# A change to a kernel

A Trainium2 kernel in Tile for eight cores. Each change is traced through the code before it is run; then its result is given, and at the end why.

## The inputs

From the reference program:

~~~python
D_MODEL = 2048
BATCH = 1
SEQ = 512
DEPTH = 1
POOL_WIDTH = D_MODEL // 2
POOL_WINDOWS = (2, 4, 8, 16)
POOL_GROUPS = len(POOL_WINDOWS)
POOL_GROUP_DIM = POOL_WIDTH // POOL_GROUPS
SB_HEAD_DIM = 128
SB_HEADS = (D_MODEL // 2) // SB_HEAD_DIM
SB_WIDTH = SB_HEADS * SB_HEAD_DIM
N_BRANCHES = 2
IN_WIDTH = POOL_WIDTH + 3 * SB_WIDTH + N_BRANCHES * D_MODEL
D_FF = 4 * D_MODEL
Q_BLOCK = 128
N_MOD = 6
EPS = 1e-6
kernel_name = "hybrid_pool_stickbreak_gated_block"
_drawn_inputs = setup_float32
def setup_float32(seed: int = 0) -> dict:
    key = jax.random.key(0)
    ks = jax.random.split(key, 20)
    f32 = jnp.float32
    L = DEPTH
    def nrm(k, shape, fan_in, gain=1.0):
        return jax.random.normal(k, shape, f32) * (gain * fan_in ** -0.5)
    return {
        "x": jax.random.normal(ks[0], (BATCH, SEQ, D_MODEL), f32),
        "c": jax.random.normal(ks[1], (BATCH, D_MODEL), f32),
        "w_ada": nrm(ks[2], (L, D_MODEL, N_MOD * D_MODEL), D_MODEL, 0.5),
        "b_ada": 0.02 * jax.random.normal(ks[3], (L, N_MOD * D_MODEL), f32),
        "norm1_w": 1.0 + 0.05 * jax.random.normal(ks[4], (L, D_MODEL), f32),
        "w_in": nrm(ks[5], (L, D_MODEL, IN_WIDTH), D_MODEL),
        "q_norm_w": 1.0 + 0.05 * jax.random.normal(ks[6], (L, SB_HEAD_DIM), f32),
        "k_norm_w": 1.0 + 0.05 * jax.random.normal(ks[7], (L, SB_HEAD_DIM), f32),
        "w_pool": nrm(ks[8], (L, POOL_GROUPS, POOL_GROUP_DIM, POOL_GROUP_DIM), POOL_GROUP_DIM),
        "pool_scale": 1.0 + 0.1 * jax.random.normal(ks[9], (L, POOL_WIDTH), f32),
        "w_a_up": nrm(ks[10], (L, POOL_WIDTH, D_MODEL), POOL_WIDTH),
        "w_b_up": nrm(ks[11], (L, SB_WIDTH, D_MODEL), SB_WIDTH),
        "w_o": nrm(ks[12], (L, D_MODEL, D_MODEL), D_MODEL),
        "norm2_w": 1.0 + 0.05 * jax.random.normal(ks[13], (L, D_MODEL), f32),
        "w_ff1": nrm(ks[14], (L, D_MODEL, D_FF), D_MODEL),
        "w_ff2": nrm(ks[15], (L, D_FF, D_MODEL), D_FF),
    }
def setup_float32(seed=0):
    import zlib
    import numpy as np
    out = dict(_drawn_inputs(seed))
    spreads = {}
    factors = {'norm1_w': 5.35, 'q_norm_w': 8.0, 'k_norm_w': 8.0, 'pool_scale': 3.803, 'norm2_w': 8.0}
    for name, (base, spread) in spreads.items():
        noise = np.random.default_rng([zlib.crc32(name.encode()), seed]).standard_normal(out[name].shape)
        drawn = base * np.exp(spread * noise) if base else spread * noise
        out[name] = __import__('jax').numpy.asarray(drawn.astype(out[name].dtype))
    for name, factor in factors.items():
        out[name] = (out[name] * factor).astype(out[name].dtype)
    return out
def setup_inputs():
    return {k: jnp.asarray(v).astype(jnp.bfloat16) for k, v in setup_float32(0).items()}
~~~

## The kernel

This version passes the check below.

~~~python
import numpy as np
import concourse.bass as bass
from concourse import mybir
BF = mybir.dt.bfloat16
F32 = mybir.dt.float32
A = mybir.AluOpType
AF = mybir.ActivationFunctionType
ET = mybir.EngineType
GROUPS = [list(range(8))]
CORES = ("core_a", "core_b", "hbm")
EPS = 1e-6
DEPTH = 4
def input_shard_spec():
    return {
        "x": (None, CORES, None),
        "w_ff1": (None, None, CORES),
        "w_ff2": (None, CORES, None),
        "w_a_up": (None, None, CORES),
        "w_b_up": (None, None, CORES),
        "w_o": (None, None, CORES),
        "norm2_w": (None, CORES),
    }
def kernel(tc, ins, outs):
    nc = tc.nc
    out = outs[0]
    x, c, w_ada, b_ada, w_in = (ins[k] for k in ("x", "c", "w_ada", "b_ada", "w_in"))
    table = np.zeros((4, 24), np.float32)
    for g, w in enumerate((2, 4, 8, 16)):
        table[g, :16] = 1.0 / np.minimum(np.arange(16) + 1, w)
        table[g, 16:21] = [1.0 / w, 1.0, g >= 1, g >= 2, g >= 3]
    pool_table = nc.inline_tensor(table, name="pool_table")
    const = tc.sbuf_pool(name="const", bufs=1)
    work = tc.sbuf_pool(name="work", bufs=2)
    wts = tc.sbuf_pool(name="wts", bufs=1)
    psum = tc.psum_pool(name="psum", bufs=8)
    SYNC = mybir.DependencyInfo(mybir.DependencyClass.Sync, mybir.DependencyReason.DATA)
    def collective(dsts, stream, sems=1):
        return tc.collective(replica_groups=GROUPS, shared_outs=dsts, sems=sems, stream=stream)
    def send(cc, i, dst, src, repeat=None, rearrange=None):
        inc = cc.remote_dma_broadcast_einops(dst, src, remote_sem=cc.sems[i], repeat=repeat, rearrange=rearrange)
        cc.wait_inc(cc.sems[i], inc, acquire=[dst])
    def exchange(dst, src, stream, repeat=None, rearrange=None):
        with collective([dst], stream) as cc:
            send(cc, 0, dst, src, repeat, rearrange)
    bulk = []
    def load(dst, src, after=None):
        inst = nc.sync.dma_start(out=dst, in_=src)
        if after is not None:
            tc.add_manual_dep(inst.ins, after.ins.name, SYNC, reason="hold a prefetch back")
        if len(bulk) >= DEPTH:
            tc.add_manual_dep(inst.ins, bulk[-DEPTH].ins.name, SYNC, reason="bound the DMA queue")
        bulk.append(inst)
        return inst
    order = tc.manual_schedule(engines={ET.PE, ET.Activation, ET.DVE, ET.SP})
    with const as cp, work as wk, wts as wp, psum as pp, order:
        def bank(shape=(128, 512), dt=F32, name="mm"):
            return pp.tile(list(shape), dt, name=name, tag="mm")
        c_row = cp.tile([16, 128], BF, name="c_row")
        xs = wk.tile([128, 1024], BF, name="xs", tag="t2", bufs=7)
        nc.scalar.dma_start(out=xs[64:128, :], in_=x[0, :, 1024:2048])
        nc.sync.dma_start(out=xs[0:64, :], in_=x[0, :, 0:1024])
        nc.scalar.dma_start(out=c_row[:], in_=c[0, :].rearrange("(k p) -> k p", p=128))
        sm_a = cp.tile([28, 128], BF, name="sm_a")
        sm_b = cp.tile([12, 128], BF, name="sm_b")
        nc.scalar.preload_act_table_set("sigmoid_and_others")
        pid = nc.sync.partition_id()
        ada_off = pid * 256 + (pid // 4) * 1024
        def load_ada(off, after=None, t=None):
            t = t if t is not None else wp.tile([128, 16, 256], BF, name="ada", tag="w8", bufs=4)
            src = w_ada[0, :, bass.ds(off, 256)].rearrange("(k p) c -> p k c", p=128)
            for s in range(0, 16, 4):
                load(t[:, s : s + 4], src[:, s : s + 4], after)
                after = None
            return t
        ada_a = load_ada(ada_off)
        ident = cp.tile([128, 128], BF, name="ident")
        ones = cp.tile([128, 128], BF, name="ones")
        ones8 = cp.tile([8, 128], F32, name="ones8")
        onesf = cp.tile([128, 128], F32, name="onesf")
        negtri = cp.tile([128, 128], BF, name="negtri")
        comb = cp.tile([128, 64], F32, name="comb")
        comb2 = cp.tile([128, 64], F32, name="comb2")
        zer = cp.tile([128, 128], BF, name="zer")
        eps1 = cp.tile([128, 1], F32, name="eps1")
        one1 = cp.tile([128, 1], F32, name="one1")
        nc.vector.memset(ones[:], 1.0)
        wsrc = wk.tile([128, 512], BF, name="wsrc", tag="t1", bufs=5)
        nc.vector.memset(wsrc[:], 0.0)
        nc.vector.memset(onesf[:], 1.0)
        nc.vector.memset(one1[:], 1.0)
        nc.vector.memset(eps1[:], EPS)
        nc.vector.memset(zer[:], 0.0)
        nc.vector.memset(ones8[:], 1.0)
        nc.gpsimd.affine_select(out=ident[:], in_=ones[:], pattern=[[-1, 128]], compare_op=A.is_equal, fill=0.0, base=0, channel_multiplier=1)
        nc.gpsimd.affine_select(out=comb[:], in_=onesf[:, 0:64], pattern=[[-1, 64]], compare_op=A.is_equal, fill=0.0, base=0, channel_multiplier=1)
        nc.gpsimd.affine_select(out=comb2[:], in_=onesf[:, 0:64], pattern=[[-1, 64]], compare_op=A.is_equal, fill=0.0, base=-64, channel_multiplier=1)
        nc.gpsimd.affine_select(out=negtri[:], in_=zer[:], pattern=[[-1, 128]], compare_op=A.is_gt, fill=-30000.0, base=0, channel_multiplier=1)
        nc.vector.tensor_add(comb[:], comb[:], comb2[:])
        ps_warm = bank(name="ps_warm")
        def warm_pe(n):
            for _ in range(n):
                nc.tensor.matmul(ps_warm[:], lhsT=ones[:], rhs=wsrc[:], start=True, stop=True)
        ps_c = bank((128, 16), BF, name="ps_c")
        nc.tensor.transpose(ps_c[:], c_row[:], ident[0:16, 0:16])
        sig_c = cp.tile([128, 16], F32, name="sig_c")
        nc.scalar.activation(sig_c[:], ps_c[:], AF.Sigmoid)
        cT = cp.tile([128, 16], BF, name="cT")
        nc.vector.tensor_tensor(cT[:], ps_c[:], sig_c[:], A.mult)
        sq_x = wk.tile([128, 1024], BF, name="sq_x", tag="t2", bufs=7)
        ss_x = cp.tile([128, 1], F32, name="ss_x")
        nc.scalar.activation(sq_x[:], xs[:], AF.Square, accum_out=ss_x[:])
        nc.scalar.preload_act_table_set("natural_log_exp_and_others")
        dg = cp.tile([128, 64], F32, name="dg")
        nc.vector.tensor_scalar(dg[:], comb[:], ss_x[:], None, A.mult)
        ps_x = bank((128, 8, 128), BF, name="ps_x")
        for b in range(8):
            nc.tensor.transpose(ps_x[:, b, :], xs[:, b * 128 : b * 128 + 128], ident[:])
        ps_r = bank((128, 64), F32, name="ps_r")
        nc.tensor.matmul(ps_r[:], lhsT=onesf[:], rhs=dg[:], start=True, stop=True)
        warm_pe(4)
        rx = cp.tile([128, 64], F32, name="rx")
        nc.scalar.activation(rx[:], ps_r[:], AF.Ln, bias=eps1[:], scale=1.0 / 2048)
        nc.scalar.activation(rx[:], rx[:], AF.Exp, scale=-0.5)
        nc.scalar.dma_start(out=sm_a[0:16, :], in_=ins["norm1_w"][0, :].rearrange("(k p) -> k p", p=128))
        mine = cp.tile([128, 16, 64], BF, name="mine")
        def make_mine(i):
            h, b = divmod(4 * i, 8)
            return nc.vector.tensor_tensor(
                mine[:, 4 * i : 4 * i + 4, :], ps_x[:, b : b + 4, h * 64 : h * 64 + 64],
                rx[:].unsqueeze(1).broadcast_to([128, 4, 64]), A.mult,
            )
        evx2 = [wp.tile([128, 2, 8, 4, 64], BF, name="evx%d" % i, tag="big8", bufs=5) for i in range(2)]
        evx = [evx2[i // 2][:, i % 2] for i in range(4)]
        evs = [cp.tile([128, 8, 2], F32, name="evs%d" % h) for h in range(2)]
        w_qkvu = wp.tile([128, 16, 4, 128], BF, name="w_qkvu", tag="w16", bufs=4)
        def load_q(k, after=None):
            src = w_in[0, k * 128 : k * 128 + 128, 0:4096].rearrange("p (j n c) -> p j n c", j=4, c=128)
            load(w_qkvu[:, k], src[:, :, bass.ds(pid, 1), :].rearrange("p j n c -> p j (n c)"), after)
        def gemv(wt, name):
            ps = bank((128, 2), F32, name="ps_" + name)
            for b in range(2):
                for k in range(16):
                    nc.tensor.matmul(
                        ps[:, b : b + 1], lhsT=wt[:, k, b * 128 : b * 128 + 128], rhs=cT[:, k : k + 1],
                        start=k == 0, stop=k == 15,
                    )
            return ps
        sTa = cp.tile([128, 28], F32, name="sTa")
        hT = wp.tile([128, 16, 512], BF, name="hT", tag="h16", bufs=1)
        ps4 = [bank(name="ps_p%d" % j) for j in range(4)]
        g1s = []
        def modulate(k):
            h, b = divmod(k, 8)
            src = evx[k // 4][:, :, k % 4, :]
            dst = hT[:, k, :].rearrange("p (r t) -> p r t", r=8)
            sh = evs[h][:, 0:4, :].rearrange("p r b -> p (r b)")
            if k % 2 == 0:
                nc.vector.tensor_scalar(dst, src, g1s[h][:, b : b + 1], sh[:, b : b + 1], A.mult, A.add)
            else:
                nc.scalar.activation(dst, src, AF.Identity, bias=sh[:, b : b + 1], scale=g1s[h][:, b : b + 1])
        def project(k):
            for j in range(4):
                nc.tensor.matmul(ps4[j][:], lhsT=w_qkvu[:, k, j, :], rhs=hT[:, k, :], start=k == 0, stop=k == 15)
        with collective(evx + [t[:] for t in evs], "x", sems=6) as cc:
            def send_x(i):
                send(cc, i, evx[i], mine[:, 4 * i : 4 * i + 4, :], repeat="R p k t -> S p R k t")
            def mod_piece(h, wt):
                ps = gemv(wt, "ada%d" % h)
                m = cp.tile([128, 2], F32, name="m%d" % h)
                inst = nc.vector.tensor_add(m[:], ps[:], sTa[:, 16 + 2 * h : 18 + 2 * h])
                send(cc, 4 + h, evs[h][:], m[:], repeat="R p b -> S p R b")
                g1 = cp.tile([128, 8], F32, name="g1%d" % h)
                nc.vector.scalar_tensor_tensor(
                    g1[:], evs[h][:, 4:8, :].rearrange("p r b -> p (r b)"), 1.0, sTa[:, 8 * h : 8 * h + 8], A.add, A.mult
                )
                g1s.append(g1)
                return inst
            nc.sync.dma_start(out=sm_a[16:18, :], in_=b_ada[0, bass.ds(ada_off, 256)].rearrange("(k p) -> k p", p=128))
            load_q(0)
            load_q(1)
            first = make_mine(0)
            send_x(0)
            make_mine(1)
            send_x(1)
            nc.sync.dma_start(
                out=sm_a[18:20, :], in_=b_ada[0, bass.ds(ada_off + 1024, 256)].rearrange("(k p) -> k p", p=128)
            )
            load_q(2, first)
            load_q(3)
            ps_sa = bank((128, 20), BF, name="ps_sa")
            nc.tensor.transpose(ps_sa[:], sm_a[0:20, :], ident[0:20, 0:20])
            nc.vector.tensor_copy(sTa[:, 0:20], ps_sa[:])
            got = mod_piece(0, ada_a)
            warm_pe(8)
            ada_b = load_ada(ada_off + 1024, got)
            for k in range(4, 8):
                load_q(k)
            for k in range(4):
                modulate(k)
            make_mine(2)
            send_x(2)
            for k in range(4):
                project(k)
            for k in range(4, 8):
                modulate(k)
            make_mine(3)
            send_x(3)
            for k in range(8, 16):
                load_q(k)
            for k in range(4, 6):
                project(k)
            mod_piece(1, ada_b)
            for k in range(6, 8):
                project(k)
            for k in range(8, 16):
                modulate(k)
            for k in range(8, 16):
                project(k)
        ps_u, ps_q, ps_k, ps_v = ps4
        nc.scalar.dma_start(out=sm_b[0:8, :], in_=ins["pool_scale"][0, :].rearrange("(k p) -> k p", p=128))
        nc.scalar.dma_start(out=sm_b[8:9, :], in_=ins["q_norm_w"][:, :])
        nc.scalar.dma_start(out=sm_b[9:10, :], in_=ins["k_norm_w"][:, :])
        nc.scalar.dma_start(out=sm_b[10:12, :], in_=ins["norm2_w"][0, :].rearrange("(k p) -> k p", p=128))
        xraw = wk.tile([128, 16, 64], BF, name="xraw", tag="t2", bufs=7)
        for h in range(2):
            nc.scalar.copy(xraw[:, h * 8 : h * 8 + 8, :], ps_x[:, :, h * 64 : h * 64 + 64])
        xoT = cp.tile([128, 8, 2, 64], BF, name="xoT")
        exchange(xoT[:], xraw[:], "r", rearrange="R p (S b) t -> S p R b t")
        ptab = cp.tile([128, 24], F32, name="ptab")
        nc.sync.dma_start(out=ptab[:], in_=pool_table[bass.ds(pid // 2, 1), :].broadcast_to([128, 24]))
        for j in range(4):
            nc.sync.dma_start(
                out=sm_a[20 + 2 * j : 22 + 2 * j, :],
                in_=b_ada[0, bass.ds(pid * 256 + (2 + j) * 2048, 256)].rearrange("(k p) -> k p", p=128),
            )
        w_gate = wp.tile([128, 16, 2, 256], BF, name="w_gate", tag="w16", bufs=4)
        for j in range(2):
            src = w_in[0, :, bass.ds(pid * 256 + 4096 + j * 2048, 256)].rearrange("(k p) c -> p k c", p=128)
            for k in range(0, 16, 4):
                load(w_gate[:, k : k + 4, j, :], src[:, k : k + 4])
        wpool = wp.tile([128, 4, 2, 256], BF, name="wpool")
        for g in range(0, 4, 2):
            load(wpool[:, g : g + 2], ins["w_pool"][0, g : g + 2].rearrange("g (b p) e -> p g b e", p=128))
        w_up = wp.tile([128, 2, 8, 256], BF, name="w_up", tag="w8", bufs=4)
        for j, nm in enumerate(("w_a_up", "w_b_up")):
            src = ins[nm][0].rearrange("(k p) c -> p k c", p=128)
            for k in range(0, 8, 4):
                load(w_up[:, j, k : k + 4], src[:, k : k + 4])
        ada_rest = {}
        w_gen = wp.tile([128, 2, 16, 256], BF, name="w_gen", tag="w16", bufs=4)
        ada_rest[1] = load_ada(pid * 256 + 3 * 2048, t=w_gen[:, 0])
        ada_rest[0] = load_ada(pid * 256 + 2 * 2048)
        w_o = wp.tile([128, 16, 256], BF, name="w_o", tag="w8", bufs=4)
        src = ins["w_o"][0].rearrange("(k p) c -> p k c", p=128)
        for k in range(0, 16, 4):
            load(w_o[:, k : k + 4], src[:, k : k + 4])
        ada_rest[2] = load_ada(pid * 256 + 4 * 2048)
        w_ff1 = [wp.tile([128, 8, 1024], BF, name="w_ff1", tag="w16", bufs=4) for _ in range(2)]
        src = ins["w_ff1"][0].rearrange("(k p) c -> p k c", p=128)
        for mh in range(2):
            for k in list(range(0, 16, 2)):
                load(
                    w_ff1[k // 8][:, k % 8 : k % 8 + 2, mh * 512 : mh * 512 + 512],
                    src[:, k : k + 2, mh * 512 : mh * 512 + 512],
                )
        ada_rest[3] = load_ada(pid * 256 + 5 * 2048, t=w_gen[:, 1])
        gates = wp.tile([128, 4, 512], F32, name="gates", tag="big8", bufs=5)
        ps_gate = {}
        def gate_mm(j, k0, k1):
            if k0 == 0:
                ps_gate[j] = bank(name="ps_g")
            for kb in range(k0, k1):
                nc.tensor.matmul(
                    ps_gate[j][:], lhsT=w_gate[:, kb, j // 2, (j % 2) * 128 : (j % 2) * 128 + 128], rhs=hT[:, kb, :],
                    start=kb == 0, stop=kb == 15,
                )
        def gate_out(j):
            nc.vector.tensor_copy(gates[:, j, :], ps_gate[j][:])
        ub = [wk.tile([128, 528], F32, name="u%d" % j, tag="t2", bufs=7) for j in range(3)]
        for t in ub:
            nc.gpsimd.memset(t[:, 0:16], 0.0)
        sqs = []
        for ps in (ps_q, ps_k):
            sq = wk.tile([128, 512], BF, name="sq_qk", tag="t1", bufs=5)
            nc.scalar.activation(sq[:], ps[:], AF.Square)
            sqs.append(sq)
        nc.vector.tensor_copy(ub[0][:, 16:528], ps_u[:])
        vT = wk.tile([128, 512], BF, name="vT", tag="t1", bufs=5)
        nc.vector.tensor_copy(vT[:], ps_v[:])
        cur = [ub[0], ub[1]]
        pooled = cp.tile([128, 512], BF, name="pooled")
        def pool_step(j):
            d = 1 << j
            nc.vector.scalar_tensor_tensor(
                cur[1][:, 16:528], cur[0][:, 16 - d : 528 - d], ptab[:, 17 + j : 18 + j], cur[0][:, 16:528],
                A.mult, A.add,
            )
            cur[:] = [cur[1], ub[2] if j % 2 == 0 else ub[1]]
        def pool_end():
            nc.vector.scalar_tensor_tensor(
                pooled[:, 16:512], cur[0][:, 32:528], ptab[:, 16:17], ub[0][:, 32:528], A.mult, A.subtract
            )
            nc.vector.tensor_tensor(cur[0][:, 16:32], cur[0][:, 16:32], ptab[:, 0:16], A.mult)
            nc.vector.tensor_tensor(pooled[:, 0:16], cur[0][:, 16:32], ub[0][:, 16:32], A.subtract)
        pool_step(0)
        pool_step(1)
        gate_mm(0, 0, 5)
        rs = []
        for sq in sqs:
            ps_ss = bank(name="ps_ss")
            nc.tensor.matmul(ps_ss[:], lhsT=ones[:], rhs=sq[:], start=True, stop=True)
            r = wk.tile([128, 512], F32, name="r_qk", tag="t2", bufs=7)
            nc.scalar.activation(r[:], ps_ss[:], AF.Ln, bias=eps1[:], scale=1.0 / 128)
            nc.scalar.activation(r[:], r[:], AF.Exp, scale=-0.5)
            rs.append(r)
        ps_sb = bank((128, 12), BF, name="ps_sb")
        nc.tensor.transpose(ps_sb[:], sm_b[:], ident[0:12, 0:12])
        sTb = cp.tile([128, 12], F32, name="sTb")
        nc.vector.tensor_copy(sTb[:], ps_sb[:])
        ps_sc = bank((128, 28), BF, name="ps_sc")
        nc.tensor.transpose(ps_sc[:], sm_a[:], ident[0:28, 0:28])
        nc.vector.tensor_copy(sTa[:, 20:28], ps_sc[:, 20:28])
        wq = cp.tile([128, 1], F32, name="wq")
        nc.vector.tensor_scalar(wq[:], sTb[:, 8:9], 128.0**-0.5, None, A.mult)
        qn = cp.tile([128, 512], BF, name="qn")
        kn = cp.tile([128, 512], BF, name="kn")
        nc.vector.scalar_tensor_tensor(qn[:], ps_q[:], wq[:], rs[0][:], A.mult, A.mult)
        gate_mm(0, 5, 16)
        pool_step(2)
        nc.vector.scalar_tensor_tensor(kn[:], ps_k[:], sTb[:, 9:10], rs[1][:], A.mult, A.mult)
        pool_step(3)
        gate_out(0)
        ps_vt = bank((128, 4, 128), BF, name="ps_vt")
        for t in range(4):
            nc.tensor.transpose(ps_vt[:, t, :], vT[:, t * 128 : t * 128 + 128], ident[:])
        zb = {}
        ps_z02 = bank(name="ps_z")
        for i in (3, 2, 1, 0):
            n = (i + 1) * 128
            if i % 2:
                z = bank(name="ps_z")[:, 0:n]
            else:
                z = ps_z02[:, 128:512] if i == 2 else ps_z02[:, 0:128]
            nc.tensor.matmul(z, lhsT=qn[:, i * 128 : n], rhs=kn[:, 0:n], start=True, stop=False)
            nc.tensor.matmul(z[:, i * 128 : n], lhsT=ident[:], rhs=negtri[:], start=False, stop=True)
            zb[i] = z
        av = {}
        def soft(i):
            n = (i + 1) * 128
            e = wk.tile([128, 512], F32, name="att_e", tag="t2", bufs=7)
            nc.scalar.activation(e[:, 0:n], zb[i], AF.Abs)
            nc.scalar.activation(e[:, 0:n], e[:, 0:n], AF.Exp, scale=-1.0)
            nc.scalar.activation(e[:, 0:n], e[:, 0:n], AF.Ln, bias=one1[:])
            nc.vector.scalar_tensor_tensor(e[:, 0:n], zb[i], 0.0, e[:, 0:n], A.max, A.add)
            cs = wk.tile([128, 512], F32, name="att_cs", tag="t2", bufs=7)
            rev = e[:, 0:n][:, ::-1]
            nc.vector.tensor_tensor_scan(cs[:, 0:n][:, ::-1], rev, rev, 0.0, A.add, A.max)
            nc.vector.tensor_tensor(cs[:, 0:n], zb[i], cs[:, 0:n], A.subtract)
            av[i] = cs
        def expo(i):
            n = (i + 1) * 128
            a = wk.tile([128, 512], BF, name="att_a", tag="t1", bufs=5)
            nc.scalar.activation(a[:, 0:n], av[i][:, 0:n], AF.Exp)
            av[i] = a
        o_sb = cp.tile([128, 512], BF, name="o_sb")
        v_sb = cp.tile([128, 4, 128], BF, name="v_sb")
        def attend_t(i):
            ps_t = bank((128, 4, 128), BF, name="ps_at")
            for j in range(i + 1):
                nc.tensor.transpose(ps_t[:, j, :], av[i][:, j * 128 : j * 128 + 128], ident[:])
            aT = wk.tile([128, 4, 128], BF, name="aT", tag="t1", bufs=5)
            nc.vector.tensor_copy(aT[:, 0 : i + 1, :], ps_t[:, 0 : i + 1, :])
            av[i] = aT
        def attend_v(i):
            ps_o = bank((128, 128), F32, name="ps_o")
            for j in range(i + 1):
                nc.tensor.matmul(ps_o[:], lhsT=v_sb[:, j, :], rhs=av[i][:, j, :], start=j == 0, stop=j == i)
            nc.vector.tensor_copy(o_sb[:, i * 128 : i * 128 + 128], ps_o[:])
        soft(3)
        pool_end()
        ev_p = cp.tile([128, 8, 64], BF, name="ev_p")
        exchange(ev_p[:], pooled[:], "p", rearrange="R p (S t) -> S p R t")
        nc.vector.tensor_copy(v_sb[:], ps_vt[:])
        gate_mm(1, 0, 16)
        soft(2)
        expo(3)
        gate_out(1)
        gate_mm(2, 0, 4)
        attend_t(3)
        soft(1)
        expo(2)
        gate_mm(2, 4, 8)
        attend_v(3)
        attend_t(2)
        gate_mm(2, 8, 12)
        soft(0)
        expo(1)
        attend_v(2)
        attend_t(1)
        expo(0)
        gate_mm(2, 12, 16)
        attend_v(1)
        attend_t(0)
        gate_out(2)
        gate_mm(3, 0, 4)
        attend_v(0)
        ev_o = wp.tile([128, 8, 512], BF, name="ev_o", tag="big8", bufs=5)
        exchange(ev_o[:], o_sb[:], "o", repeat="R p t -> S p R t")
        ps_m = bank((128, 8, 64), F32, name="ps_m")
        for eb in range(8):
            g = eb // 2
            for b in range(2):
                nc.tensor.matmul(
                    ps_m[:, eb, :], lhsT=wpool[:, g, b, (eb % 2) * 128 : (eb % 2) * 128 + 128],
                    rhs=ev_p[:, 2 * g + b, :], start=b == 0, stop=b == 1,
                )
        mixed = cp.tile([128, 8, 64], BF, name="mixed")
        nc.vector.tensor_tensor(mixed[:], ps_m[:], sTb[:, 0:8].unsqueeze(2).broadcast_to([128, 8, 64]), A.mult)
        ev_m = wp.tile([128, 8, 8, 64], BF, name="ev_m", tag="big8", bufs=5)
        exchange(ev_m[:], mixed[:], "p", repeat="R p k t -> S p R k t")
        gate_mm(3, 4, 16)
        gate_out(3)
        sg = gates
        for j in (0, 2, 1, 3):
            nc.scalar.activation(sg[:, j, :], gates[:, j, :], AF.Sigmoid)
        nc.scalar.preload_act_table_set("natural_log_exp_and_others")
        mods = {}
        def gemv_rest(j):
            ps = gemv(ada_rest[j], "adr%d" % j)
            m = cp.tile([128, 2], F32, name="mod%d" % j)
            nc.vector.tensor_add(m[:], ps[:], sTa[:, 20 + 2 * j : 22 + 2 * j])
            mods[j] = m
        gemv_rest(1)
        sh2 = cp.tile([128, 2], BF, name="sh2")
        nc.vector.tensor_copy(sh2[:], mods[1][:])
        ev_sh2 = cp.tile([128, 8, 2], BF, name="ev_sh2")
        exchange(ev_sh2[:], sh2[:], "s", repeat="R p b -> S p R b")
        ev_mg = []
        for cb in range(2):
            ps_ya = bank(name="ps_ya")
            for k in range(8):
                nc.tensor.matmul(
                    ps_ya[:].rearrange("p (r t) -> p r t", r=8), lhsT=w_up[:, 0, k, cb * 128 : cb * 128 + 128],
                    rhs=ev_m[:, :, k, :], start=k == 0, stop=k == 7,
                )
            t1 = wk.tile([128, 512], F32, name="mg1", tag="t2", bufs=7)
            nc.vector.tensor_tensor(t1[:], ps_ya[:], sg[:, cb, :], A.mult)
            ps = bank(name="ps_yb")
            for k in range(8):
                nc.tensor.matmul(
                    ps[:], lhsT=w_up[:, 1, k, cb * 128 : cb * 128 + 128], rhs=ev_o[:, k, :], start=k == 0, stop=k == 7
                )
            t2 = wk.tile([128, 512], F32, name="mg2", tag="t2", bufs=7)
            nc.vector.tensor_tensor(t2[:], ps[:], sg[:, 2 + cb, :], A.mult)
            mg = wk.tile([128, 512], BF, name="mg", tag="t1", bufs=5)
            nc.vector.tensor_add(mg[:], t1[:], t2[:])
            ev = wp.tile([128, 8, 512], BF, name="ev_mg", tag="big8", bufs=5)
            exchange(ev[:], mg[:], "m%d" % cb, repeat="R p t -> S p R t")
            ev_mg.append(ev)
        gemv_rest(0)
        gemv_rest(2)
        gate1, scale2 = mods[0], mods[2]
        g2 = cp.tile([128, 2], F32, name="g2")
        nc.vector.scalar_tensor_tensor(g2[:], scale2[:], 1.0, sTb[:, 10:12], A.add, A.mult)
        gg = cp.tile([128, 2], F32, name="gg")
        nc.vector.tensor_tensor(gg[:], g2[:], gate1[:], A.mult)
        xog = cp.tile([128, 2, 512], BF, name="xog")
        for cb in range(2):
            nc.vector.tensor_scalar(
                xog[:, cb, :].rearrange("p (r t) -> p r t", r=8), xoT[:, :, cb, :], g2[:, cb : cb + 1], None, A.mult
            )
        ps_w = [bank(name="ps_w") for _ in range(2)]
        for k in range(8):
            for cb in range(2):
                nc.tensor.matmul(
                    ps_w[cb][:], lhsT=w_o[:, 2 * k, cb * 128 : cb * 128 + 128], rhs=ev_mg[0][:, k, :],
                    start=k == 0, stop=False,
                )
        x1b = cp.tile([128, 2, 512], BF, name="x1b")
        ev_x1 = [wp.tile([128, 8, 512], BF, name="ev_x1%d" % cb, tag="big8", bufs=5) for cb in range(2)]
        sqs = []
        for cb in range(2):
            for k in range(8):
                nc.tensor.matmul(
                    ps_w[cb][:], lhsT=w_o[:, 2 * k + 1, cb * 128 : cb * 128 + 128], rhs=ev_mg[1][:, k, :],
                    start=False, stop=k == 7,
                )
            x1g = wk.tile([128, 512], BF, name="x1g", tag="t1", bufs=5)
            nc.vector.scalar_tensor_tensor(x1g[:], ps_w[cb][:], gg[:, cb : cb + 1], xog[:, cb, :], A.mult, A.add)
            exchange(ev_x1[cb][:], x1g[:], "m%d" % cb, repeat="R p t -> S p R t")
            x1 = wk.tile([128, 512], F32, name="x1", tag="t2", bufs=7)
            nc.vector.scalar_tensor_tensor(
                x1[:].rearrange("p (r t) -> p r t", r=8), ps_w[cb][:].rearrange("p (r t) -> p r t", r=8),
                gate1[:, cb : cb + 1], xoT[:, :, cb, :], A.mult, A.add,
            )
            sq = wk.tile([128, 512], BF, name="sq_x1", tag="t1", bufs=5)
            nc.scalar.activation(sq[:], x1[:], AF.Square)
            sqs.append(sq)
            nc.scalar.copy(x1b[:, cb, :], x1[:])
        ps_b = bank((128, 8), F32, name="ps_b")
        for m in range(8):
            for kb in range(16):
                nc.tensor.matmul(
                    ps_b[:, m : m + 1], lhsT=w_ff1[kb // 8][:, kb % 8, m * 128 : m * 128 + 128],
                    rhs=ev_sh2[:, kb // 2, kb % 2 : kb % 2 + 1], start=kb == 0, stop=kb == 15,
                )
        b1 = cp.tile([128, 8], F32, name="b1")
        nc.vector.tensor_copy(b1[:], ps_b[:])
        w_ff2 = [wp.tile([128, 4, 2048], BF, name="w_ff2", tag="w16", bufs=4) for _ in range(2)]
        src = ins["w_ff2"][0].rearrange("(k p) c -> p k c", p=128)
        for k in range(8):
            for hf in range(2):
                load(w_ff2[k // 4][:, k % 4, hf * 1024 : hf * 1024 + 1024], src[:, k, hf * 1024 : hf * 1024 + 1024])
        fT = wp.tile([128, 8, 512], BF, name="fT", tag="h16", bufs=1)
        ps_f = {}
        def ff1_mm(m, piece):
            if piece == 0:
                ps_f[m] = bank(name="ps_f")
            for k in range(8):
                kb = 2 * k + piece
                nc.tensor.matmul(
                    ps_f[m][:], lhsT=w_ff1[kb // 8][:, kb % 8, m * 128 : m * 128 + 128], rhs=ev_x1[piece][:, k, :],
                    start=piece == 0 and k == 0, stop=piece == 1 and k == 7,
                )
        def ff1_out(m):
            t = wk.tile([128, 512], F32, name="ft", tag="t2", bufs=7)
            nc.vector.tensor_tensor(t[:], ps_f[m][:], r2[:], A.mult)
            nc.vector.tensor_scalar(t[:], t[:], b1[:, m : m + 1], 0.0, A.add, A.max)
            nc.scalar.activation(fT[:, m, :], t[:], AF.Square)
        for m in range(2):
            ff1_mm(m, 0)
        ps_s2 = bank((1, 512), F32, name="ps_s2")
        for cb in range(2):
            nc.tensor.matmul(ps_s2[:], lhsT=ones[:, 0:1], rhs=sqs[cb][:], start=cb == 0, stop=cb == 1)
        s2 = wk.tile([1, 512], F32, name="s2", tag="t2", bufs=7)
        nc.vector.tensor_copy(s2[:], ps_s2[:])
        ev_s2 = wk.tile([8, 512], F32, name="ev_s2", tag="t2", bufs=7)
        exchange(ev_s2[:], s2[:], "s", repeat="R o t -> S (R o) t")
        for m in range(2, 4):
            ff1_mm(m, 0)
        ps_r2 = bank(name="ps_r2")
        nc.tensor.matmul(ps_r2[:], lhsT=ones8[:], rhs=ev_s2[:], start=True, stop=True)
        r2 = cp.tile([128, 512], F32, name="r2")
        nc.scalar.activation(r2[:], ps_r2[:], AF.Ln, bias=eps1[:], scale=1.0 / 2048)
        nc.scalar.activation(r2[:], r2[:], AF.Exp, scale=-0.5)
        for m in range(4):
            ff1_mm(m, 1)
            ff1_out(m)
        gemv_rest(3)
        dgate2 = cp.tile([128, 2, 128], BF, name="dgate2")
        for b in range(2):
            nc.vector.tensor_scalar(dgate2[:, b, :], ident[:], mods[3][:, b : b + 1], None, A.mult)
        for m in range(4, 8):
            ff1_mm(m, 0)
            ff1_mm(m, 1)
            ff1_out(m)
        chunks = [(0, 128), (128, 128), (256, 128), (384, 64), (448, 64)]
        recvs = {}
        def ff2(tb):
            t0, n = chunks[tb]
            part_t = wk.tile([128, 2048], BF, name="part", tag="x4", bufs=2)
            part = part_t[:, 0 : 16 * n].rearrange("p (o t) -> p o t", o=16)
            for og in range(4):
                ps = bank((128, 4, 128), F32, name="ps_f2")
                for o4 in range(4):
                    o = og * 4 + o4
                    for m in range(8):
                        nc.tensor.matmul(
                            ps[:, o4, 0:n], lhsT=w_ff2[m // 4][:, m % 4, o * 128 : o * 128 + 128],
                            rhs=fT[:, m, t0 : t0 + n], start=m == 0, stop=m == 7,
                        )
                if og % 2 == 0:
                    nc.vector.tensor_copy(part[:, og * 4 : og * 4 + 4, :], ps[:, :, 0:n])
                else:
                    nc.scalar.copy(part[:, og * 4 : og * 4 + 4, :], ps[:, :, 0:n])
            recv_t = wp.tile([128, 2048], BF, name="recv", tag="w8", bufs=4)
            recv = recv_t[:, 0 : 16 * n].rearrange("p (r b t) -> p r b t", r=8, b=2)
            exchange(recv, part, "f%d" % (tb % 2), rearrange="R p (S b) t -> S p R b t")
            recvs[tb] = recv
        def finish(tb):
            t0, n = chunks[tb]
            recv = recvs[tb]
            ps = bank((128, 256), F32, name="ps_fin")
            for b in range(2):
                for r in range(8):
                    nc.tensor.matmul(
                        ps[0:n, b * 128 : b * 128 + 128], lhsT=recv[:, r, b, :], rhs=dgate2[:, b, :],
                        start=r == 0, stop=False,
                    )
                nc.tensor.matmul(
                    ps[0:n, b * 128 : b * 128 + 128], lhsT=x1b[:, b, t0 : t0 + n], rhs=ident[:], start=False, stop=True
                )
            ob = wk.tile([128, 256], BF, name="ob")
            nc.scalar.copy(ob[0:n], ps[0:n])
            ev_out = wp.tile([128, 8, 256], BF, name="ev_out", tag="w8", bufs=4)
            exchange(ev_out[0:n], ob[0:n], "g%d" % (tb % 2), repeat="R p f -> S p R f")
            nc.sync.dma_start(out=out[0, t0 : t0 + n, :], in_=ev_out[0:n].rearrange("p r f -> p (r f)"))
        for tb in range(len(chunks)):
            ff2(tb)
            if tb:
                finish(tb - 1)
        finish(len(chunks) - 1)
~~~

## The check

Each version is built for the chip and then run in the instruction-level simulator with its race detector on. The run must end, and the outputs must be finite and agree with the reference within bounds. A version can fail by a data race, a semaphore race, a deadlock, NaN or inf, wrong values, a read of memory that it has not written, or a refusal by the build. The simulator fills memory that was never written with NaN and refuses most reads of bytes that still belong to an earlier tile. Tile gives a tile its slot at its first write; tiles of one tag take their slots in the order in which the code first writes them, while other ready work may be reordered; a deadlock over slots is found when the kernel is built.

## Change 1, to the kernel above

~~~diff
--- before.py
+++ after.py
@@ -205,8 +205,23 @@
                 modulate(k)
             make_mine(3)
             send_x(3)
+            ptab = cp.tile([128, 24], F32, name="ptab")
+            small = [
+                (ptab[:], pool_table[bass.ds(pid // 2, 1), :].broadcast_to([128, 24])),
+                (
+                    sm_a[20:28, :].rearrange("(j k) p -> j k p", k=2),
+                    b_ada[0, 4096:12288].rearrange("(j n c) -> j n c", j=4, n=8)[:, bass.ds(pid, 1), :]
+                    .rearrange("j n (k p) -> j (n k) p", p=128),
+                ),
+                (sm_b[0:8, :], ins["pool_scale"][0, :].rearrange("(k p) -> k p", p=128)),
+                (sm_b[8:9, :], ins["q_norm_w"][:, :]),
+                (sm_b[9:10, :], ins["k_norm_w"][:, :]),
+                (sm_b[10:12, :], ins["norm2_w"][0, :].rearrange("(k p) -> k p", p=128)),
+            ]
             for k in range(8, 16):
                 load_q(k)
+                if k >= 10:
+                    nc.sync.dma_start(out=small[k - 10][0], in_=small[k - 10][1])
             for k in range(4, 6):
                 project(k)
             mod_piece(1, ada_b)
@@ -217,22 +232,11 @@
             for k in range(8, 16):
                 project(k)
         ps_u, ps_q, ps_k, ps_v = ps4
-        nc.scalar.dma_start(out=sm_b[0:8, :], in_=ins["pool_scale"][0, :].rearrange("(k p) -> k p", p=128))
-        nc.scalar.dma_start(out=sm_b[8:9, :], in_=ins["q_norm_w"][:, :])
-        nc.scalar.dma_start(out=sm_b[9:10, :], in_=ins["k_norm_w"][:, :])
-        nc.scalar.dma_start(out=sm_b[10:12, :], in_=ins["norm2_w"][0, :].rearrange("(k p) -> k p", p=128))
         xraw = wk.tile([128, 16, 64], BF, name="xraw", tag="t2", bufs=7)
         for h in range(2):
             nc.scalar.copy(xraw[:, h * 8 : h * 8 + 8, :], ps_x[:, :, h * 64 : h * 64 + 64])
         xoT = cp.tile([128, 8, 2, 64], BF, name="xoT")
         exchange(xoT[:], xraw[:], "r", rearrange="R p (S b) t -> S p R b t")
-        ptab = cp.tile([128, 24], F32, name="ptab")
-        nc.sync.dma_start(out=ptab[:], in_=pool_table[bass.ds(pid // 2, 1), :].broadcast_to([128, 24]))
-        for j in range(4):
-            nc.sync.dma_start(
-                out=sm_a[20 + 2 * j : 22 + 2 * j, :],
-                in_=b_ada[0, bass.ds(pid * 256 + (2 + j) * 2048, 256)].rearrange("(k p) -> k p", p=128),
-            )
         w_gate = wp.tile([128, 16, 2, 256], BF, name="w_gate", tag="w16", bufs=4)
         for j in range(2):
             src = w_in[0, :, bass.ds(pid * 256 + 4096 + j * 2048, 256)].rearrange("(k p) c -> p k c", p=128)
~~~

### Trace

1. The diff, in its order.
   - First hunk, allocation: `ptab` (const pool, `[128, 24]` F32) is now allocated inside the "x" collective, after `send_x(3)`.
   - First hunk, list: `small` has six (destination, source) pairs: `ptab`, `sm_a[20:28, :]` viewed as `[4, 2, 128]`, and four pieces of `sm_b`. Their sources are `pool_table`, `b_ada`, `pool_scale`, `q_norm_w`, `k_norm_w` and `norm2_w`.
   - First hunk, loop: each trip with `k >= 10` issues one `small` DMA on the sync queue after `load_q(k)`.
   - Second hunk: four scalar-queue DMAs into `sm_b`, the old `ptab` allocation and load, and four sync DMAs into `sm_a` pairs are removed.
   - No PSUM bank, pool tag, slot count or explicit semaphore changes.

2. Loop count. `for k in range(8, 16)` with `if k >= 10`: k=8 and k=9 issue none. k=10 issues `small[0]`, k=12 issues `small[2]`, and k=15 issues `small[5]`. Six trips meet six entries, so no index leaves the list and no entry is skipped.

3. Queue order and holds on SP. Could a small DMA wait for something behind it?
   - The order before it is ada_a (4 loads), q0 to q3, ada_b (4 loads, the first held by `got`), q4 to q7, then q8 to q15.
   - `load` holds each bulk load by `bulk[-DEPTH]` with DEPTH 4, so q10 waits for q6 and q15 for q11. The small DMAs are not appended to `bulk`, so these pairings stay.
   - `got` is the DVE add in `mod_piece(0, ada_a)`. It needs `sTa`, the transpose of `sm_a[0:20]`, and ada_a, all of whose SP loads precede the held load in SP order.
   - The small sources are inputs or the inline table, and the destinations have no earlier reader. No cycle arises.

4. First readers of the moved bytes.
   - `ptab` is first read by `pool_step(0)`, after the collective, under the same name.
   - `sm_b` is first read by `nc.tensor.transpose(ps_sb[:], sm_b[:], ident[0:12, 0:12])`. The writes cover rows 0:8, 8:9, 9:10 and 10:12, which is all 12 rows.
   - `sm_a[20:28]` is first read by `nc.tensor.transpose(ps_sc[:], sm_a[:], ident[0:28, 0:28])`.
   - Tile derives the DMA waits from these reads, so changing the issuing queue from scalar to sync leaves no unguarded read. The Trainium skill says that order on a queue is not completion, but nothing here relies on queue order.

5. Earlier accesses to `sm_a`. Rows 0:16 come from `norm1_w`, 16:18 and 18:20 from `b_ada`, and the first transpose reads `sm_a[0:20, :]`. By their names the new rows 20:28 are disjoint from these, so there is no write-after-read question there. The removed scalar DMAs held no wait that another instruction used.

6. Source of the merged `b_ada` load.
   - `b_ada[0, 4096:12288]` holds 8192 elements. With j=4 and n=8, c is 256.
   - `bass.ds(pid, 1)` picks offset `pid * 256`. Splitting c into k=2 and p=128 gives shape `[4, 2, 128]` with steps 2048, 128 and 1.
   - For pid=0, j=0 it starts at 4096. For pid=7, j=3 it starts at 4096 + 6144 + 1792 = 12032 and ends at 12288, inside the row.
   - The old form `pid * 256 + (2 + j) * 2048` gives 12032 for the same case. The values read are the same.

7. Destination of the merged load. `sm_a[20:28, :].rearrange("(j k) p -> j k p", k=2)` starts at partition 20. The row is 128 elements, so the dims are j with step 256 (two rows) and count 4, k with step 128 (one row) and count 2, and p with step 1 and count 128. Dim 0 therefore names partitions 20, 22, 24 and 26, and the second dim steps one whole partition.
   Does a DMA follow that second step to partitions 21, 23, 25 and 27? The Trainium skill's DMA page, in its rules for kernel authors, answers no for an SBUF-side pattern whose non-leading dim steps whole partitions. The kernel builds and runs, but the partition comes from dim 0 only, and later steps stay inside that partition's row. The exemption is for a destination walked through a shape register; this one is an immediate slice of a tile.

8. Could the j and k dims fold into one step of eight rows? By the steps alone they could: 256 = 2 * 128. The source cannot fold the same pair, since its j step is 2048 and its k step is 128, so 2 * 128 is not 2048. The two sides keep the common shape `[4, 2, 128]` as printed, and no printed line folds the destination. Whether the builder rewrites the pattern is not shown. That is the main reservation.

9. Consequence under the stated rule.
   - For j=0, k=0 lands in partition 20, elements 0:128. k=1 lands in partition 20, elements 128:256, which is 256 bytes past the start of `sm_a`'s row and outside the tile.
   - For j=3, the same happens at partition 26. Rows 21, 23, 25 and 27 receive nothing.
   - No other line writes those rows: the four old pair loads are gone, and `const` tiles have a slot of their own.

10. Following rows 21 to 27. The transpose into `ps_sc` takes all 28 rows. `nc.vector.tensor_copy(sTa[:, 20:28], ps_sc[:, 20:28])` then carries at least columns 21, 23, 25 and 27. `gemv_rest(1)` adds `sTa[:, 22:24]`, so column 23 enters `mods[1]`, then `sh2`, and is exchanged to all cores. `gemv_rest(0)` adds column 21 into `gate1`. Memory never written is NaN in the simulator, so NaN passes into `ps_sc`.

11. Remaining operands.
    - The `ptab` load is the same broadcast row as before, with `pid` taken from the sync engine and used on the sync engine.
    - The `sm_b` pieces have single-step partition dims.
    - All are plain copies without a cast, legal on the sync queue. The tables in `pool_scale` and `norm2_w` keep their row positions 0:8 and 10:12.

12. Weighing. Reordering the queue, the list indices, the source arithmetic and the new readers all close. The one fault is the destination view of `sm_a[20:28, :]`, which steps partitions in its second dim. By the DMA rule the odd rows stay unwritten and their NaN reaches the transpose. The misplaced bytes past the row rank behind it. If the pattern is resolved row by row before issue, the data is identical to the old loads and the version passes, so the forecast carries that doubt. Forecast: NaN arising from rows 21, 23, 25 and 27.

Verdict before the run: it produces NaN or inf (chance of passing: 45 in 100).

### Result

The version read memory that it had not written, or went out of bounds.

~~~text
concourse.bass_interp.WorkerFailure: Worker process crashed during simulation: 1 (exit code 1), 2 (exit code 1), 3 (exit code 1), 4 (exit code 1), 5 (exit code 1), 7 (exit code 1), 8 (exit code 1)
Worker 1 raised ValueError: sm_a_113: access pattern [[256, 4], [1, 256]] at element offset 2560, with 2-byte elements, spans bytes [0, 512) of each partition, counted from the tensor's first byte there, but the tensor's bytes there are [0, 256). On trn2 a run past the end does not wrap into the next partition: it lands on whatever is allocated after the tensor in the same one. Keep the access inside the tensor, or allocate one tensor that covers the whole range
(The other workers' errors are in this exception's `raised`, and on stderr.)
~~~

## Trying a fix

Steps 7 and 9 already found this. Offset 2560 is row 20 of 128 elements; `[[256, 4], [1, 256]]` is j, then k and p joined into 256 elements. Those 512 bytes overrun the 256-byte row. Each pair of rows gets its own DMA with partitions in dim 0.

~~~diff
--- before.py
+++ after.py
@@ -209,9 +209,11 @@
             small = [
                 (ptab[:], pool_table[bass.ds(pid // 2, 1), :].broadcast_to([128, 24])),
-                (
-                    sm_a[20:28, :].rearrange("(j k) p -> j k p", k=2),
-                    b_ada[0, 4096:12288].rearrange("(j n c) -> j n c", j=4, n=8)[:, bass.ds(pid, 1), :]
-                    .rearrange("j n (k p) -> j (n k) p", p=128),
-                ),
+                *[
+                    (
+                        sm_a[20 + 2 * j : 22 + 2 * j, :],
+                        b_ada[0, bass.ds(pid * 256 + (2 + j) * 2048, 256)].rearrange("(k p) -> k p", p=128),
+                    )
+                    for j in range(4)
+                ],
                 (sm_b[0:8, :], ins["pool_scale"][0, :].rearrange("(k p) -> k p", p=128)),
                 (sm_b[8:9, :], ins["q_norm_w"][:, :]),
@@ -222,5 +224,6 @@
                 load_q(k)
                 if k >= 10:
-                    nc.sync.dma_start(out=small[k - 10][0], in_=small[k - 10][1])
+                    for dst, piece in small[k - 10 :: 6]:
+                        nc.sync.dma_start(out=dst, in_=piece)
             for k in range(4, 6):
                 project(k)
~~~

Each `sm_a` destination is now two whole rows with partitions in dim 0, and its source is the one the passing kernel used. The list grows to nine entries; `small[k - 10 :: 6]` takes entries 0 and 6, 1 and 7, 2 and 8, then 3, 4 and 5, so each is issued once. The remaining risk is an ordering fault of the moved loads that the first error hid. Steps 3 to 5 argue against one, so a pass is likely. Chance of passing: 92 in 100.

The patched version passed the check.

The pass confirms that two-row slices with partitions in dim 0 cure the fault, and that the moved loads hide no second failure in the simulator; the patched version was not run on a chip. Both hunks were tested together. The patch gives up the merging: `b_ada` again takes four DMAs, nine small ones in all. The move to the sync queue among the `load_q` calls stays. No other printed SBUF destination needs this mending.

## Why change 1 failed

The deciding rule is in the message and in the Trainium skill's DMA page: the partition comes from dim 0 alone, and a later whole-row step runs on along the same partition. The fault is real on a chip too: the second half of each run lands in whatever follows `sm_a`, and the odd rows get nothing. Before the change, each pair was loaded as a plain two-row slice.

The trace in hindsight. The cause was right, but the predicted symptom was wrong: NaN was forecast and the run stopped at the out-of-bounds access. Step 7 decided the cause, and step 9 gave the partitions and the overrun correctly.

Step 12 is false: "The misplaced bytes past the row rank behind it". The overrun is met first; the NaN path of step 10 was not run.

Step 8 is false: "The two sides keep the common shape `[4, 2, 128]`". The message shows the destination with k and p merged. Its "one step of eight rows" should be eight steps of one row. Its reservation about folding is settled: j and k were not folded into partitions, and the patched version, which needs no such folding, passed.

To carry over. When small loads are merged into one DMA, check that the SBUF side walks its partitions through dim 0 alone, unless it is a destination walked through a shape register. A split such as `"(j k) p -> j k p"` of the partition axis, where k and p are merged into one run as here, runs past the row, and this check reports the overrun before any unwritten rows are read.
